# A change to a kernel

A Trainium2 kernel in Tile. Each change is traced through the code before it is run; then its result is given, and at the end why.

## The inputs

From the reference program:

~~~python
D_MODEL = 1024
BATCH = 1
SEQ = 128
DEPTH = 2
DEC_BATCH = 1
DEC_SEQ = 1024
PAST_LEN = 256
GRID_W = 64
ROPE_THETA = 10000.0
NORM_EPS = 1e-6
Q_BLOCK = 128
D_MIX = D_MODEL
BRANCH = D_MIX // 4
HEAD_DIM = 64
GQA_HEADS = BRANCH // HEAD_DIM
GQA_KV_HEADS = GQA_HEADS // 2
GLA_HEADS = 4
GLA_DV = BRANCH // GLA_HEADS
GLA_DK = GLA_DV // 2
GLA_LR = 16
GLA_TAU = 16.0
GLA_CHUNK = 64
MLA_HEADS = 4
MLA_V = BRANCH // MLA_HEADS
MLA_NOPE = 64
MLA_ROPE = 32
MLA_Q_RANK = 3 * D_MODEL // 16
MLA_KV_RANK = D_MODEL // 8
SSD_HEADS = 4
SSD_HEAD_DIM = BRANCH // SSD_HEADS
SSD_GROUPS = 2
SSD_STATE = 64
SSD_CONV = 5
SSD_CHUNK = 64
SSD_CONV_CH = BRANCH + 2 * SSD_GROUPS * SSD_STATE
PROJ_SIZES = (
    GQA_HEADS * HEAD_DIM, GQA_KV_HEADS * HEAD_DIM, GQA_KV_HEADS * HEAD_DIM, BRANCH,
    GLA_HEADS * GLA_DK, GLA_HEADS * GLA_DK, GLA_HEADS * GLA_DV, 2 * GLA_LR, BRANCH,
    MLA_Q_RANK, MLA_KV_RANK, MLA_ROPE, BRANCH,
    BRANCH, SSD_CONV_CH, 2 * SSD_HEADS,
)
~~~

The reference program's inputs, by name, type and shape:

~~~text
x_prompt: float32 [1, 128, 1024]
x_sample: float32 [1, 1024, 1024]
c: float32 [1, 1024]
cache_gqa_k: float32 [1, 2, 256, 2, 64]
cache_gqa_v: float32 [1, 2, 256, 2, 64]
cache_mla_ckv: float32 [1, 2, 256, 128]
cache_mla_krope: float32 [1, 2, 256, 32]
state_gla: float32 [1, 2, 2, 4, 32, 64]
state_ssd: float32 [1, 2, 2, 4, 64, 64]
c_ctx: float32 [1024]
w_ada: float32 [2, 1024, 3072]
b_ada: float32 [2, 3072]
norm_pre: float32 [2, 1024]
norm_post: float32 [2, 1024]
w_in: float32 [2, 1024, 2952]
w_out: float32 [2, 1024, 1024]
gqa_q_norm: float32 [2, 64]
gqa_k_norm: float32 [2, 64]
gla_w_gate: float32 [2, 2, 16, 128]
gla_b_gate: float32 [2, 2, 128]
gla_norm: float32 [2, 64]
mla_q_norm: float32 [2, 192]
mla_kv_norm: float32 [2, 128]
mla_w_uq: float32 [2, 192, 384]
mla_w_ukv: float32 [2, 128, 512]
ssd_conv_w: float32 [2, 5, 512]
ssd_conv_b: float32 [2, 512]
ssd_dt_bias: float32 [2, 2, 4]
ssd_a_log: float32 [2, 2, 4]
ssd_d: float32 [2, 4]
ssd_norm: float32 [2, 256]
~~~

## The kernel

This version passes the check below. Parts that the changes do not touch are left out, as marked.

~~~python
from contextlib import ExitStack
from itertools import chain, zip_longest
import concourse.bass as bass
import concourse.tile as tile
from concourse import mybir
from concourse._compat import with_exitstack
F32 = mybir.dt.float32
F32R = mybir.dt.float32r
I32 = mybir.dt.int32
AF = mybir.ActivationFunctionType
ALU = mybir.AluOpType
AX = mybir.AxisListType
PSUM = bass.MemoryType.PSUM
DRAM = bass.MemoryType.DRAM
L = 2
D = 1024
KD = 8
T = 9
TOK = T * 128
KT = 11
KEYS = KT * 128
WO_AT, WO_N = 5, 5
STEPS = (13, 19, 13, 25, 22, 20, 19, 0)
EPS = 1e-6
G_XBC, G_SM, G_LV, G_QK, G_GQA, G_MLA, G_MG = 0, 512, 808, 1320, 1832, 2344, 2696
PROJ = 2952
@with_exitstack
def hybrid_trunk_kernel(ctx: ExitStack, tc: tile.TileContext, a):
    nc = tc.nc
    pe, dve, act, pool, sp = nc.tensor, nc.vector, nc.scalar, nc.gpsimd, nc.sync
    const = ctx.enter_context(tc.tile_pool(name="const", bufs=1))
    vec = ctx.enter_context(tc.tile_pool(name="vec", bufs=1))
    dram = ctx.enter_context(tc.tile_pool(name="dram", bufs=1, space=DRAM))
    ps = ctx.enter_context(tc.tile_pool(name="ps", bufs=1, space=PSUM))
    def psA(name="psA"):
        return ps.tile([128, 512], F32, name=name, tag="A", bufs=2)
    def psB(name="psB"):
        return ps.tile([128, 512], F32, name=name, tag="B", bufs=2)
    def psC(name="psC"):
        return ps.tile([128, 512], F32, name=name, tag="C", bufs=1)
    def psD(name="psD"):
        return ps.tile([128, 512], F32, name=name, tag="D", bufs=3)
    flip = [0]
    def psAB(name="psP"):
        flip[0] ^= 1
        return psA(name) if flip[0] else psB(name)
    cc = const.tile([128, KD, 2], F32, name="cc")
    sp.dma_start(out=cc, in_=a["cc"])
    th0 = const.tile([128, KD, 2], F32, name="th0")
# ... lines 50 to 52 left out
    cch = const.tile([128, KD, 4], F32R, name="cch")
    dve.tensor_copy(cch[:, :, 0:2], cc)
    dve.tensor_tensor(out=cch[:, :, 2:4], in0=cc, in1=cch[:, :, 0:2], op=ALU.subtract)
    sel = const.tile([4, 2], F32, name="sel")
    sp.dma_start(out=sel, in_=a["sel"])
    mhalf = const.tile([128, 8], F32, name="mhalf")
    pool.memset(mhalf, -0.5)
    zero = const.tile([128, 1], F32, name="zero")
    pool.memset(zero, 0.0)
    pick = const.tile([128, 2, 2], F32, name="pick")
# ... lines 63 to 65 left out
    ident = const.tile([128, 128], F32, name="ident")
    identr = const.tile([128, 128], F32R, name="identr")
    tri = const.tile([128, 3, 128], F32, name="tri")
    TRI_F, TRI_B, ONES = (tri[:, i, :] for i in range(3))
    mask = tri.bitcast(I32)
    gcum = const.tile([128, 2, 131], F32, name="gcum")
    strict = const.tile([128, 2, 128], F32R, name="strict")
    bm = const.tile([128, 256], F32, name="bm")
    hm = const.tile([128, 4], F32, name="hm")
    def load_constants(pl):
        dve.tensor_copy(identr, ident)
        for x, name in ((tri, "tri"), (gcum, "gcum"), (bm, "bm"), (hm, "hm")):
            sp.dma_start(out=x, in_=a[name])
        st = pl.tile([128, 2, 128], F32, name="st")
        sp.dma_start(out=st, in_=a["strict"])
        dve.tensor_copy(strict, st)
    def scratch(name, shape):
        return dram.tile(shape, F32, name=name)
    def rstd(rs, ss, n, c):
        pool.tensor_scalar(out=rs, in0=ss, scalar1=1.0 / n, scalar2=EPS, op0=ALU.mult, op1=ALU.add)
        pool.tensor_tensor(out=rs, in0=rs, in1=mhalf[:, 0:c], op=ALU.pow)
    def bcast_row(dst, src):
        sp.dma_start(out=dst, in_=src.partition_broadcast(128))
    def ada_cols(p, k0, n, part, ac, sc, l):
        x = (ac if part == 1 else sc)[:, k0:k0 + n, :]
        bc = vec.tile([128, 2, KD], F32, name="bc", tag="bc", bufs=2)
        sp.dma_start(out=bc, in_=a["b_col"][l])
        dve.tensor_tensor(out=x, in0=p[:, 0:2 * n].rearrange("p (k r) -> p k r", r=2),
                          in1=bc[:, part, k0:k0 + n].unsqueeze(2).to_broadcast([128, n, 2]), op=ALU.add)
        if part == 1:
            np_c = vec.tile([128, KD], F32, name="np_c", tag="np_c", bufs=2)
            sp.dma_start(out=np_c, in_=a["norm_pre"][l])
            dve.scalar_tensor_tensor(out=x, in0=x, scalar=1.0, in1=np_c[:, k0:k0 + n].unsqueeze(2).to_broadcast([128, n, 2]),
                                     op0=ALU.add, op1=ALU.mult)
    def ada0(wpool, ac, sc, between):
        for n, (part, half) in enumerate(((1, 0), (0, 0), (1, 1), (0, 1))):
            o = part * D + half * 512
            p = psAB("ada")
            for k in range(KD):
                st = wpool.tile([128, 512], F32, name="ast", tag="ast", bufs=11)
                load = sp.dma_start(out=st, in_=a["w_ada"][0, k * 128:(k + 1) * 128, o:o + 512])
                hi = wpool.tile([128, 512], F32R, name="ahi", tag="ahi", bufs=4)
                act.copy(hi, st)
                lo = wpool.tile([128, 512], F32R, name="alo", tag="alo", bufs=4)
                (pool if k % 4 == 3 else dve).tensor_tensor(out=lo, in0=st, in1=hi, op=ALU.subtract)
                ada_rows(p, k, hi, lo)
            mod = wpool.tile([4, 512], F32, name="mod", tag="mod", bufs=2)
# ... lines 113 to 117 left out
    def ada_rows(p, k, hi, lo):
        pe.matmul(p[0:4, :], lhsT=cch[:, k, :], rhs=hi, start=(k == 0), stop=False, skip_group_check=True)
        pe.matmul(p[0:2, :], lhsT=cch[:, k, 0:2], rhs=lo, start=False, stop=(k == KD - 1), skip_group_check=True)
    def ada_put(mod, half, part, ac, sc, l):
        p = psD("adaT")
        for k in range(4):
            pe.matmul(p[:, 2 * k:2 * k + 2], lhsT=mod[:, k * 128:(k + 1) * 128], rhs=sel, start=(k == 0), stop=(k == 3),
                      skip_group_check=True)
        ada_cols(p, half * 4, 4, part, ac, sc, l)
    def ada_steps(l, parts, wpool, ac, sc, d_gate):
        for part, half in parts:
            o = part * D + half * 512
            acc = wpool.tile([128, 2, 512], F32, name="acc", tag="acc", bufs=1)
            for k in range(KD):
                st = wpool.tile([128, 512], F32, name="ast", tag="ast", bufs=2)
                sp.dma_start(out=st, in_=a["w_ada"][l, k * 128:(k + 1) * 128, o:o + 512])
                for r in range(2):
# ... lines 135 to 137 left out
                    elif r and part == 2:
                        pr = wpool.tile([128, 512], F32, name="pr", tag="pr", bufs=1)
# ... lines 140 to 145 left out
            if part == 2:
                gr = wpool.tile([2, 512], F32, name="gr", tag="gr", bufs=1)
# ... lines 148 to 159 left out
    PARTS = [(p, h) for p in (1, 0, 2) for h in range(2)]
    def mod_tiles(l):
        return (vec.tile([128, KD, 2], F32, name="ac", bufs=2), vec.tile([128, KD, 2], F32, name="sc", bufs=2),
                scratch(f"d_gate{l}", [2, D]))
    def make_xh(xt, xh, wk):
        ss = wk.tile([128, 1], F32, name="ss", tag="ss", bufs=2)
        rs = wk.tile([128, 1], F32, name="rs", tag="rs", bufs=2)
        act.activation(out=xh, in_=xt, func=AF.Square, accum_out=ss)
        rstd(rs, ss, D, 1)
        dve.tensor_scalar(out=xh, in0=xt, scalar1=rs, scalar2=None, op0=ALU.mult)
        return xh
    def make_h(l, xh, t, ac, sc, hh, hl, wk, hb):
        r = 0 if t == 0 else 1
        h32 = wk.tile([128, KD, 128], F32, name="h32", tag="h32", bufs=hb)
# ... lines 174 to 190 left out
    def load_w(src, n, wpool, tag="w", bufs=None):
        bufs = bufs or WB[0]
        st = wpool.tile([128, 512], F32, name=f"{tag}st", tag=f"{tag}st", bufs=WB[1] if tag == "w" else 2)
        loads.append(sp.dma_start(out=st[:, 0:n], in_=src).ins)
        hi = wpool.tile([128, 512], F32R, name=f"{tag}hi", tag=f"{tag}hi", bufs=bufs)
        dve.tensor_copy(hi[:, 0:n], st[:, 0:n])
        lo = wpool.tile([128, 512], F32R, name=f"{tag}lo", tag=f"{tag}lo", bufs=bufs)
        eng = pool if tag == "w" and WB[2] else dve
        WB[2] = WB[2] if WB[2] > 1 else 1 - WB[2]
        eng.tensor_tensor(out=lo[:, 0:n], in0=st[:, 0:n], in1=hi[:, 0:n], op=ALU.subtract)
        return hi, lo
    def mm3(p, pairs, first=True, last=True):
        n = len(pairs)
        for i, (lt, rh) in enumerate(pairs):
            pe.matmul(p, lhsT=lt, rhs=rh, start=(first and i == 0), stop=(last and i == n - 1))
    def proj_tok(l, hh, hl, wpool, off, n, consume, rows=iter(())):
        ws = [load_w(a["w_in"][l, k * 128:(k + 1) * 128, off:off + n], n, wpool) for k in range(KD)]
        next(rows, None)
        next(rows, None)
        for t in range(T):
            next(rows, None)
            p = psAB()
            s = slice(t * 128, (t + 1) * 128)
            pairs = [(k, x, i) for k in range(KD) for x, i in ((hh, 0), (hh, 1), (hl, 0))]
            if t < 2:
                pairs.sort(key=lambda z: z[1] is hl)
            pairs = [(x[:, k, s], ws[k][i][:, 0:n]) for k, x, i in pairs]
            mm3(p[:, 0:n], pairs)
            consume(t, p)
            for _ in range(2 - t % 2):
                next(steps_[0], None)
    def proj_T(l, hh, hl, wpool, off, nct, consume, after=None):
# ... lines 223 to 240 left out
    WB = [10, 3, 2]
    def x_rows(l, t):
        if l:
            return d_x[t * 128:(t + 1) * 128, :]
        return a["x_prompt"] if t == 0 else a["x_sample"][(t - 1) * 128:t * 128, :]
    SIDES = ("right", "left")
    hTp = ctx.enter_context(ExitStack())
    def open_h(l):
        p = hTp.enter_context(tc.tile_pool(name="hT", bufs=1, side=SIDES[0], reuse_waits="tile"))
        return (p.tile([128, KD, TOK], F32R, name="hh"), p.tile([128, KD, TOK], F32R, name="hl"))
# ... lines 251 to 254 left out
    wk0 = st0.enter_context(tc.tile_pool(name="wk0", bufs=1, side=SIDES[1], reuse_waits="tile"))
    def x_hat(t):
        xt = wk0.tile([128, D], F32, name="xt", tag="xt", bufs=2)
        sp.dma_start(out=xt, in_=x_rows(0, t))
        return make_xh(xt, wk0.tile([128, D], F32, name="xh", tag="xh", bufs=4), wk0)
    def open_first(l, st):
        return st.enter_context(tc.tile_pool(name=f"f{l}", bufs=1, side=SIDES[1], reuse_waits="tile"))
    xhs = {}
    fp = open_first(0, st0)
    with tc.tile_pool(name="wa", bufs=1, side=SIDES[1], reuse_waits="tile") as wa0:
        def between():
            sp.dma_start(out=ident, in_=a["ident"])
            xhs[0] = x_hat(0)
        ada_load = ada0(wa0, *mods[0][0:2], between)
    def first_rows():
        for t in range(T):
            for i in range(t, min(t + 3, T)):
                if i not in xhs:
                    xhs[i] = x_hat(i)
            make_h(0, xhs.pop(t), t, mods[0][0], mods[0][1], hh, hl, wk0, 2)
            yield
    below = ()
    for l in range(L):
# ... lines 278 to 284 left out
        d_gt = scratch(f"d_gt{l}", [4, 128, TOK])
# ... lines 286 to 289 left out
        hgn = vec.tile([128, 256], F32, name="hgn")
# ... lines 291 to 295 left out
        else:
            WB[:] = (8, 4, 1)
            wp = st1.enter_context(tc.tile_pool(name=f"w{l}", bufs=1, side=sd, reuse_waits="tile"))
        def cons_lv(t, p):
            vt = qk.tile([128, 768], F32, name="vv", tag=("QA0", "QB0")[t % 2]) if l else fp.tile([128, 768], F32, name="vv", tag="vv", bufs=2)
            vv, th = vt[:, 0:512], vt[:, 512:768]
            act.copy(vv[:, 0:256], p[:, 0:256])
            act.activation(out=th, in_=p[:, 256:512], func=AF.Tanh, scale=0.5)
            dve.scalar_tensor_tensor(out=th, in0=th, scalar=1.0, in1=p[:, 256:512], op0=ALU.add, op1=ALU.mult)
            pool.tensor_tensor(out=vv[:, 256:512], in0=th, in1=hgn, op=ALU.mult)
            sp.dma_start(out=d_tok[t, :, 0:512], in_=vv)
        with tc.issue_after(ada_load) if l == 0 else ExitStack():
            proj_tok(l, hh, hl, wp if l else fp, G_LV, 512, cons_lv, first_rows() if l == 0 else iter(()))
        with tc.issue_after(loads[-1]):
            if l == 0:
                load_constants(fp)
            g6 = vec.tile([128, 384], F32, name="g6")
            bcast_row(g6, a["g6"][l])
            gq = vec.tile([128, 192], F32, name="gq")
            bcast_row(gq, a["mla_q_norm"][l])
            gkv = vec.tile([128, 128], F32, name="gkv")
            bcast_row(gkv, a["mla_kv_norm"][l])
            dvec = vec.tile([128, 256], F32, name="dvec")
            bcast_row(dvec, a["ssd_d"][l])
            sng = vec.tile([128, 256], F32, name="sng")
            bcast_row(sng, a["ssd_norm"][l])
            dtb = vec.tile([128, 8], F32, name="dtb")
            bcast_row(dtb, a["dt_bias"][l])
            nea = vec.tile([128, 8], F32, name="nea")
# ... lines 325 to 327 left out
            cw = vec.tile([128, 4, 6], F32, name="cw")
            sp.dma_start(out=cw, in_=a["conv"][l])
            dve.tensor_scalar(out=cw, in0=cw, scalar1=0.5, scalar2=None, op0=ALU.mult)
            wg = vec.tile([33, 256], F32, name="wg")
# ... lines 332 to 335 left out
        lp = lps.enter_context(tc.tile_pool(name=f"lp{l}", bufs=1, side=op, reuse_waits="tile"))
        qT = lp.tile([128, 2, TOK], F32, name="qT")
        kT = lp.tile([128, KEYS], F32, name="kT")
        vg = lp.tile([128, KT, 128], F32, name="vg")
        qn = lp.tile([128, 2, TOK], F32, name="qn")
        qr = lp.tile([128, TOK], F32, name="qr")
        ckh = lp.tile([128, KEYS], F32R, name="ckh")
        ckl = lp.tile([128, KEYS], F32R, name="ckl")
        krt = lp.tile([128, KT, 32], F32, name="krt")
        dtv = lp.tile([128, T, 8], F32, name="dtv")
        av = lp.tile([128, T, 8], F32, name="av")
        avh = lp.tile([128, T, 8], F32R, name="avh")
        avl = lp.tile([128, T, 8], F32R, name="avl")
        ec = lp.tile([128, 216], F32, name="ec")
        wdt = lp.tile([128, 2, T, 4], F32, name="wdt")
        WB[:] = (8, 2, 2) if l + 1 < L else (8, 4, 2)
        with st1:
            if l + 1 < L:
                wp = st1.enter_context(tc.tile_pool(name=f"w{l}", bufs=1, side=sd, reuse_waits="tile"))
                mods[l + 1] = mod_tiles(l + 1)
                wa = st1.enter_context(tc.tile_pool(name=f"was{l}", bufs=1, side=sd, reuse_waits="tile"))
                steps_[0] = chain(ada_steps(l, PARTS[4:6] if l == 0 else (), wa, *mods[l]), ada_steps(l + 1, PARTS, wa, *mods[l + 1]))
            wks = ExitStack()
            wk = wks.enter_context(tc.tile_pool(name=f"wka{l}", bufs=1, side=sd, reuse_waits="tile"))
            lgl = wk.tile([128, T, 32], F32, name="lgl")
            def cons_sm(t, p):
                th = wk.tile([128, 256], F32, name="th", tag="th", bufs=2)
                act.activation(out=th, in_=p[:, 0:256], func=AF.Tanh, scale=0.5)
                dve.scalar_tensor_tensor(out=th, in0=th, scalar=1.0, in1=p[:, 0:256], op0=ALU.add, op1=ALU.mult)
                sp.dma_start(out=d_sz[t], in_=th)
                act.copy(lgl[:, t, :], p[:, 256:288])
                dve.tensor_tensor(out=dtv[:, t, :], in0=p[:, 288:296], in1=dtb, op=ALU.add)
            proj_tok(l, hh, hl, wp, G_SM, 296, cons_sm)
            def sm(name):
                return wk.tile([128, T, 8], F32, name=name)
# ... lines 371 to 398 left out
            glT = wk.tile([33, TOK], F32, name="glT")
# ... lines 400 to 405 left out
            for t0, n in ((0, 2), (2, 2), (4, 2), (6, 2), (8, 1)):
# ... lines 407 to 412 left out
                lx = wk.tile([128, 512], F32, name="lx", tag="lx", bufs=1)
                le = wk.tile([128, 512], F32, name="le", tag="le", bufs=1)
# ... lines 415 to 421 left out
            def gate_out(dst, ch, p):
                g = wk.tile([128, 384], F32, name="gg", tag="gg", bufs=2)
                act.activation(out=g, in_=p[:, 0:384], func=AF.Tanh, scale=0.5)
                dve.scalar_tensor_tensor(out=g, in0=g, scalar=1.0, in1=p[:, 0:384], op0=ALU.add, op1=ALU.mult)
                sp.dma_start(out=dst[:, ch * 384:(ch + 1) * 384], in_=g)
            proj_T(l, hh, hl, wp, G_MG, 2, lambda ct, ch, p: gate_out(d_gt[2 + ct], ch, p))
            wks.close()
            with tc.tile_pool(name=f"cv{l}", bufs=1, side=sd, reuse_waits="tile") as cv:
                xp = {}
                def cons_xbc(ct, ch, p):
                    if ch == 0:
                        x = xp[ct] = cv.tile([128, 1160], F32, name="xpad", tag="xpad", bufs=2)
                        pool.memset(x[:, 0:2], 0.0)
                        pool.memset(x[:, 130:134], 0.0)
                        pool.memset(x[:, 1158:1160], 0.0)
                        act.copy(x[:, 2:130], p[:, 0:128])
                        act.copy(x[:, 134:390], p[:, 128:384])
                    else:
                        act.copy(xp[ct][:, 6 + ch * 384:6 + (ch + 1) * 384], p[:, 0:384])
                def after_xbc(ct):
                    x = xp.pop(ct)
                    y = cv.tile([128, 1156], F32, name="yc", tag="yc", bufs=2)
# ... lines 444 to 453 left out
                    if ct < 3:
                        for t0, n in ((0, 3), (3, 3), (6, 3)):
# ... lines 456 to 460 left out
                            xs = cv.tile([128, 3, 128], F32, name="xs", tag="xs", bufs=2)
# ... lines 462 to 464 left out
            wk = wks.enter_context(tc.tile_pool(name=f"wkb{l}", bufs=1, side=sd, reuse_waits="tile"))
            def cons_gqa(t, p):
                kt = 0 if t == 0 else t + 2
                ropes = wk.tile([128, 192], F32, name="ropes", tag="ropes", bufs=2)
                sp.dma_start(out=ropes, in_=a["rope"][t * 128:(t + 1) * 128, :])
                act.copy(vg[:, kt, :], p[:, 384:512])
                sq = wk.tile([128, 384], F32, name="sq", tag="sq", bufs=2)
                act.activation(out=sq, in_=p[:, 0:384], func=AF.Square)
                ss = wk.tile([128, 6], F32, name="ss6", tag="ss6", bufs=2)
                dve.tensor_reduce(out=ss, in_=sq.rearrange("p (h d) -> p h d", d=64), axis=AX.X, op=ALU.add)
                rstd(ss, ss, 64, 6)
                z = wk.tile([128, 384], F32, name="z", tag="z", bufs=2)
                dve.tensor_tensor(out=z.rearrange("p (h d) -> p h d", d=64), in0=p[:, 0:384].rearrange("p (h d) -> p h d", d=64),
                                  in1=ss.unsqueeze(2).to_broadcast([128, 6, 64]), op=ALU.mult)
                pool.tensor_tensor(out=z, in0=z, in1=g6, op=ALU.mult)
                if t == 0:
                    act.dma_start(out=a["o_gqa_k"][l], in_=z[:, 256:384])
                    act.dma_start(out=a["o_gqa_v"][l], in_=vg[:, 0, :])
                r = wk.tile([128, 384], F32, name="r", tag="r", bufs=2)
# ... lines 484 to 497 left out
                act.copy(qT[:, :, t * 128:(t + 1) * 128], tp[:, 0:256].rearrange("p (a b) -> p a b", b=128))
                act.copy(kT[:, kt * 128:(kt + 1) * 128], tp[:, 256:384])
            proj_tok(l, hh, hl, wp, G_GQA, 512, cons_gqa)
            ck = wk.tile([128, 2, 128], F32, name="ck", tag="z", bufs=2)
            sp.dma_start(out=ck, in_=a["cache_k"][l].rearrange("(t p) c -> p t c", p=128))
            sp.dma_start(out=vg[:, 1:3, :], in_=a["cache_v"][l].rearrange("(t p) c -> p t c", p=128))
# ... lines 504 to 507 left out
            c1h = wk.tile([128, TOK], F32R, name="c1h")
            c1l = wk.tile([128, TOK], F32R, name="c1l")
            c2s = wk.tile([128, TOK], F32R, name="c2s")
            def cons_mla(t, p):
                kt = 0 if t == 0 else t + 2
                ropes = wk.tile([128, 192], F32, name="ropes", tag="ropes", bufs=2)
                sp.dma_start(out=ropes, in_=a["rope"][t * 128:(t + 1) * 128, :])
                z = wk.tile([128, 384], F32, name="z", tag="z", bufs=2)
                ss = wk.tile([128, 6], F32, name="ss6", tag="ss6", bufs=2)
# ... lines 517 to 527 left out
                r = wk.tile([128, 384], F32, name="r", tag="r", bufs=2)
# ... lines 529 to 548 left out
            cc2 = wk.tile([128, 2, 128], F32, name="ck", tag="z", bufs=2)
# ... lines 550 to 557 left out
            u2h = wp.tile([128, 512], F32R, name="whi", tag="whi", bufs=WB[0])
            u2 = wp.tile([128, 512], F32, name="wst", tag="wst", bufs=WB[1])
# ... lines 560 to 562 left out
            u2l = wp.tile([128, 512], F32R, name="wlo", tag="wlo", bufs=WB[0])
            pool.tensor_tensor(out=u2l[0:64, :], in0=u2[0:64, :], in1=u2h[0:64, :], op=ALU.subtract)
            for ch in range(3):
                s = slice(ch * 384, (ch + 1) * 384)
                rc = wk.tile([128, 384], F32, name="rc", tag="sq", bufs=2)
                sp.dma_start(out=rc, in_=a["ropeT"][0, :, s])
                rn = wk.tile([128, 384], F32, name="rn", tag="r", bufs=2)
                sp.dma_start(out=rn, in_=a["ropeT"][1, :, s])
                for ct in range(4):
# ... lines 572 to 579 left out
                    else:
                        z = wk.tile([128, 384], F32, name="z", tag="z", bufs=2)
# ... lines 582 to 585 left out
            KA, KB, QA, QB = [], [], [], []
            def qk_tiles(pl, i):
                KA.append(pl.tile([128, KEYS], F32R, name=f"KA{i}"))
                KB.append(pl.tile([98, KEYS], F32R, name=f"KB{i}"))
                QA.append(pl.tile([128, TOK], F32R, name=f"QA{i}"))
                QB.append(pl.tile([98, TOK], F32R, name=f"QB{i}"))
            qk = st2.enter_context(tc.tile_pool(name=f"qk{l}", bufs=1, side=op, reuse_waits="tile"))
            qk_tiles(qk, 0)
            mxp = st2.enter_context(tc.tile_pool(name=f"mxp{l}", bufs=1, side=op, reuse_waits="tile"))
            state = {}
            def maxima(sets, mpass, mr, psX=psA):
                qb = sets[3]
                mx = mxp.tile([128, T, 3], F32, name="mx", tag="mx", bufs=2)
                lt_m, rh_m = mpass
                for t in range(T):
# ... lines 601 to 611 left out
                    nm = mxp.tile([128, 4], F32, name="nm", tag="nm", bufs=2)
# ... lines 613 to 616 left out
                    m = mxp.tile([128, 4, 2], F32R, name="m", tag="m", bufs=2)
# ... lines 618 to 625 left out
            KC = [slice(o, o + 352) for o in range(0, KEYS, 352)]
            QC = [slice(o, o + 384) for o in range(0, TOK, 384)]
            def both(xs, ys):
                for _ in zip_longest(xs, ys):
                    yield
            def prep_gqa(h):
                kv = h // 2
                ka, kb, qa, qb = sets = KA[kv], KB[kv], QA[h % 2], QB[h % 2]
                r = slice(kv * 64, kv * 64 + 64)
                r2 = slice(64 - kv * 64, 128 - kv * 64)
                rq = slice((h % 2) * 64, (h % 2) * 64 + 64)
                rq2 = slice(64 - (h % 2) * 64, 128 - (h % 2) * 64)
                q = qT[:, h // 2, :]
                eng = pool if h else dve
                def rest():
                    for x in QC:
                        act.copy(qb[0:64, x], q[rq, x])
                        yield
                    if h % 2 == 0:
                        act.copy(kb[64:66, :], ONES[64:66, 0:1].to_broadcast([2, KEYS]))
                        for x in KC:
                            eng.tensor_tensor(out=kb[0:64, x], in0=kT[r, x], in1=ka[r, x], op=ALU.subtract)
                            yield
                if h % 2 == 0:
                    for x in KC:
                        act.copy(ka[r, x], kT[r, x])
                        act.copy(ka[r2, x], kT[r, x])
                        yield
                for x in QC:
                    act.copy(qa[rq, x], q[rq, x])
                    eng.tensor_tensor(out=qa[rq2, x], in0=q[rq, x], in1=qa[rq, x], op=ALU.subtract)
                    yield
                yield from both(maxima(sets, (qa, ka), 64, psA if h else psD), rest())
            def run_gqa(h):
                kv = h // 2
                if h % 2 == 0:
                    state["v"] = yield from v_tiles(vg, kv)
                    state["st"] = {}
                yield attend(h, [(KA[kv], QA[h % 2]), (KB[kv][0:66], QB[h % 2][0:66])], 64.0 ** -0.5, *state["v"], d_gt[kv], kv, state["st"])
            wk = wks.enter_context(tc.tile_pool(name=f"wkg{l}", bufs=1, side=sd, reuse_waits="tile"))
            mxs = prep_gqa(0)
            def cons_qk(ct, ch, p):
                if ct < 2:
                    g = wk.tile([128, 384], F32, name="gg", tag="gg", bufs=2)
                    act.copy(g, p[:, 0:384])
                    sp.dma_start(out=d_qk[ct, :, ch * 384:(ch + 1) * 384], in_=g)
                else:
                    gate_out(d_gt[ct - 2], ch, p)
                for _ in range(2):
                    next(mxs, None)
# ... lines 676 to 680 left out
        with ExitStack() as sta:
            sks = ExitStack()
            sk = sks.enter_context(tc.tile_pool(name=f"sk{l}", bufs=1, side=op, reuse_waits="tile"))
            nrm = sta.enter_context(tc.tile_pool(name=f"nrm{l}", bufs=1, side=sd, reuse_waits="tile"))
            at = sta.enter_context(tc.tile_pool(name=f"at{l}", bufs=1, side=sd, reuse_waits="tile"))
            qk_tiles(at, 1)
            def W(shape, name, bufs=1, dt=F32, tag=None):
                return sk.tile(shape, dt, name=name, tag=tag or name, bufs=bufs)
            def put_oT(kd, t, o):
                tp = psD("oT")
                for i in range(2):
                    pe.transpose(tp[:, i * 128:(i + 1) * 128], o[:, i * 128:(i + 1) * 128], ident)
                os_ = W([128, 2, 128], "s_oT", 2)
                act.copy(os_, tp[:, 0:256].rearrange("p (a b) -> p a b", b=128))
                sp.dma_start(out=d_oT[kd:kd + 2, :, t * 128:(t + 1) * 128].rearrange("a p c -> p a c"), in_=os_)
            def heads(x):
                return x.rearrange("p (h d) -> p h d", d=64)
# ... lines 698 to 700 left out
            def gla(d):
                S = W([128, 256], f"g_S{d}", 2)
                sp.dma_start(out=S, in_=a["st_gla"][l, d])
                for n, t in enumerate([*(range(T - 1, 0, -1) if d else range(1, T)), 0]):
                    last = n == T - 2
                    if t == 0:
                        S = None
# ... lines 708 to 715 left out
                    E = W([128, 131], f"g_E{d}")
# ... lines 717 to 738 left out
                    A = Az[d]
# ... lines 740 to 744 left out
                    if not last:
                        U = psD("U")
# ... lines 747 to 760 left out
                    S = Sn
# ... lines 762 to 782 left out
            def h_rows(t, d):
                return a["st_ssd"][l, d] if t == (T - 1 if d else 1) else d_hs[d, t]
            def ssd_states(d):
                Hs = [W([128, 256], f"d_H{d}{i}") for i in range(2)]
                H = Hs[0]
                sp.dma_start(out=H, in_=a["st_ssd"][l, d])
                pool.memset(Hs[1], 0.0)
                for t in [*(range(T - 1, 1, -1) if d else range(1, T - 1)), 0]:
# ... lines 791 to 795 left out
                    U = psD("dU")
# ... lines 797 to 809 left out
                    H = Hn
                    sp.dma_start(out=d_hs[d, t - 1 if d else t + 1], in_=H)
                    yield
            def ssd_out():
                for t in (0, 4, 5, 3, 6, 2, 7, 1, 8):
# ... lines 815 to 827 left out
                    for d, tr in enumerate((TRI_F, TRI_B)):
                        R = []
# ... lines 830 to 839 left out
                    DT = W([128, 4, 128], "d_DT")
# ... lines 841 to 886 left out
            wko = stk.enter_context(tc.tile_pool(name=f"wko{l}", bufs=1, side=op, reuse_waits="tile"))
            wo = st3.enter_context(tc.tile_pool(name=f"wo{l}", bufs=1, side=op, reuse_waits="tile"))
            wh, wl = [], []
            def load_wo(k):
                w = wo.tile([128, D], F32, name="wost", tag="wost", bufs=2)
                sp.dma_start(out=w, in_=a["w_out"][l, k * 128:(k + 1) * 128, :])
                if k < WO_N:
                    h, lo = (wo.tile([128, D], F32R, name=f"wo{x}{k}") for x in "hl")
                elif k == WO_N:
                    hl = lp.tile([128, 2, D], F32R, name="wohl", tag="qT")
                    h, lo = hl[:, 0, :], hl[:, 1, :]
                else:
                    h, lo = (lp.tile([128, D], F32R, name=f"wo{k}", tag=x) for x in (("ckh", "ckl"), ("qr", "kT"))[k - WO_N - 1])
                act.copy(h, w)
                (pool if k % 2 else dve).tensor_tensor(out=lo, in0=w, in1=h, op=ALU.subtract)
                wh.append(h)
                wl.append(lo)
            QBLK = ((0, 128, (0,)), (128, 512, tuple(range(1, KT))), (640, 512, tuple(range(1, KT))))
            def attend(h, spasses, scale, vh, vl, gate_rows, kd, st):
                for b, (q0, nq, kts) in enumerate(QBLK):
                    qs = slice(q0, q0 + nq)
                    po = psC("po")
                    for j, kt in enumerate(kts):
                        ks = slice(kt * 128, (kt + 1) * 128)
                        sp_ = psB("st")
                        for i, (kx, qx) in enumerate(spasses):
                            anchors["pe"] = pe.matmul(sp_[:, 0:nq], lhsT=kx[:, ks], rhs=qx[:, qs], start=(i == 0), stop=(i == len(spasses) - 1))
                        Ph = at.tile([128, 512], F32R, name="Ph", tag="Ph", bufs=5)
                        act.activation(out=Ph[:, 0:nq], in_=sp_[:, 0:nq], func=AF.Exp, scale=scale)
                        P = at.tile([128, 512], F32, name="P", tag="P", bufs=5)
                        anchors["act"] = act.activation(out=P[:, 0:nq], in_=sp_[:, 0:nq], func=AF.Exp, scale=scale)
                        Pl = at.tile([128, 512], F32R, name="Pl", tag="Pl", bufs=2)
                        anchors["pool" if j % 2 else "dve"] = (pool if j % 2 else dve).tensor_tensor(out=Pl[:, 0:nq], in0=P[:, 0:nq],
                                                                                                     in1=Ph[:, 0:nq], op=ALU.subtract)
                        last = j == len(kts) - 1
                        pe.matmul(po[0:65, 0:nq], lhsT=vh[:, kt, :], rhs=Ph[:, 0:nq], start=(j == 0), stop=False, skip_group_check=True)
                        pe.matmul(po[0:65, 0:nq], lhsT=vh[:, kt, :], rhs=Pl[:, 0:nq], start=False, stop=False, skip_group_check=True)
                        pe.matmul(po[0:64, 0:nq], lhsT=vl[:, kt, :], rhs=Ph[:, 0:nq], start=False, stop=last, skip_group_check=True)
                        if not last:
                            yield
                    if h % 2 == 0:
                        st[b] = nrm.tile([128, 512 if b else 128], F32, name=f"Ou{b}", tag=f"Ou{b}")
                    O = st[b]
                    i = h % 2
                    den = nrm.tile([1, 512], F32, name="den", tag="den", bufs=1)
                    act.copy(den[:, 0:nq], po[64:65, 0:nq])
                    sp.dma_start(out=d_den[kd, i, qs], in_=den[:, 0:nq])
                    act.copy(O[64 * i:64 * i + 64, 0:nq], po[0:64, 0:nq])
                    if i:
                        c = nq // 64
                        rc = nrm.tile([128, 8], F32, name="rc", tag="rc", bufs=2)
                        for j in range(2):
                            sp.dma_start(out=rc[64 * j:64 * j + 64, 0:c], in_=d_den[kd, j, qs].rearrange("(p c) -> p c", c=c))
                        dve.reciprocal(out=rc[:, 0:c], in_=rc[:, 0:c])
                        R = nrm.tile([128, 512], F32, name="R", tag="R", bufs=2)
                        for j in range(2):
                            sp.dma_start(out=d_rec[kd, j, qs].rearrange("(p c) -> p c", c=c), in_=rc[64 * j:64 * j + 64, 0:c])
                            sp.dma_start(out=R[64 * j:64 * j + 64, 0:nq], in_=d_rec[kd, j, qs].partition_broadcast(64))
                        g = nrm.tile([128, 512], F32, name="gt", tag="gt", bufs=2)
                        sp.dma_start(out=g[:, 0:nq], in_=gate_rows[:, qs])
                        dve.scalar_tensor_tensor(out=g[:, 0:nq], in0=O, scalar=0.5, in1=g[:, 0:nq], op0=ALU.mult, op1=ALU.mult)
                        pool.tensor_tensor(out=g[:, 0:nq], in0=g[:, 0:nq], in1=R[:, 0:nq], op=ALU.mult)
                        sp.dma_start(out=d_oT[kd, :, qs], in_=g[:, 0:nq])
                    yield
            def v_tiles(v, i):
                vh = at.tile([128, KT, 65], F32R, name="vh", tag="vh", bufs=2)
                vl = at.tile([128, KT, 64], F32R, name="vl", tag="vl", bufs=2)
                x = v[:, :, i * 64:(i + 1) * 64]
                dve.tensor_copy(vh[:, :, 64:65], ONES[:, 0:KT].unsqueeze(2))
                for k in (slice(0, 6), slice(6, KT)):
                    dve.tensor_copy(vh[:, k, 0:64], x[:, k])
                    dve.tensor_tensor(out=vl[:, k], in0=x[:, k], in1=vh[:, k, 0:64], op=ALU.subtract)
                    yield
                return vh, vl
            def prep_mla(h):
                pr, i = h // 2, h % 2
                ka, kb, qa, qb = KA[i], KB[i], QA[i], QB[i]
                if h == 0:
                    wu = at.tile([128, 512], F32, name="wu", tag="P", bufs=5)
                    wuhl = lp.tile([128, 2, TOK], F32R, name="wuhl", tag="qT")
                    wuh, wul = wuhl[:, 0, 0:512], wuhl[:, 1, 0:512]
                    sp.dma_start(out=wu, in_=a["w_ukv"][l])
                    dve.tensor_copy(wuh, wu)
                    pool.tensor_tensor(out=wul, in0=wu, in1=wuh, op=ALU.subtract)
                    state["w"] = wuh, wul
                    yield
                wuh, wul = state["w"]
                if pr == 0:
                    for t0, n in ((0, 4), (4, 4), (8, 3)):
# ... lines 976 to 979 left out
                        act.copy(ka[64:96, s], tp[0:32, 0:n * 128])
                        dve.tensor_tensor(out=ka[96:128, s], in0=tp[0:32, 0:n * 128], in1=ka[64:96, s], op=ALU.subtract)
                        yield
                if i == 0:
                    kn = state["kn"] = lp.tile([128, KEYS], F32, name="kn", tag="kT")
                    vm = state["vm"] = lp.tile([128, KT, 128], F32, name="vm", tag="vg")
                kn, vm = state["kn"], state["vm"]
                r = slice(i * 64, i * 64 + 64)
                rr = slice(h * 32, h * 32 + 32)
# ... lines 989 to 1000 left out
                def rest():
                    c = slice(256 + pr * 128, 384 + pr * 128)
                    for t0, n in ((0, 4), (4, 4), (8, 3)) if i == 0 else ():
                        p = psB("vm")
                        for j in range(n):
                            s = slice((t0 + j) * 128, (t0 + j + 1) * 128)
                            for m, (x, y) in enumerate(((ckh, wuh), (ckl, wuh), (ckh, wul))):
                                pe.matmul(p[:, j * 128:(j + 1) * 128], lhsT=x[:, s], rhs=y[:, c], start=(j + m == 0),
                                          stop=(j == n - 1 and m == 2), skip_group_check=True)
                        act.copy(vm[:, t0:t0 + n, :], p[:, 0:n * 128].rearrange("p (t c) -> p t c", c=128))
                        yield
                    for x in QC:
                        dve.tensor_tensor(out=qa[0:64, x], in0=qn[r, pr, x], in1=qb[0:64, x], op=ALU.subtract)
                        act.copy(qa[96:128, x], qr[rr, x])
                        dve.tensor_tensor(out=qa[64:96, x], in0=qr[rr, x], in1=qb[64:96, x], op=ALU.subtract)
# ... lines 1016 to 1024 left out
            def run_mla(h):
                pr, i = h // 2, h % 2
                if i == 0:
                    state["st"] = {}
                vh, vl = yield from v_tiles(state["vm"], i)
                yield attend(h, [(KA[i][0:96], QB[i][0:96]), (KA[i], QA[i]), (KB[i], QB[i])], 96.0 ** -0.5, vh, vl, d_gt[2 + pr], 6 + pr,
                             state["st"])
            anchors = {}
            def paced(steps):
                with ExitStack() as st:
                    for x in anchors.values():
                        st.enter_context(tc.issue_after(x.ins))
                    return next(steps, None)
            def weights():
                for k in range(KD):
                    load_wo(k)
                    yield
# ... lines 1042 to 1045 left out
                def nxt():
                    if n < 7:
                        f, g, h = heads_[n + 1]
                        yield from f(h)
                        for x in g(h):
                            box.append(x)
                            yield
# ... lines 1053 to 1081 left out
            def op_start(t):
                ot = wo.tile([128, KD, 128], F32, name="ot", tag="wost", bufs=2)
                if t % 2:
                    oo = (ot, *(qk.tile([128, KD, 128], F32R, name=f"o{x}", tag=f"{x}0") for x in ("QA", "QB")))
                else:
                    o = lp.tile([128, 2, KD, 128], F32R, name="ohl", tag="qn")
                    oo = (ot, o[:, 0], o[:, 1])
                px = (psA, psD)[t] if t < 2 else (psA if t % 2 else psB)
                pp = (px("op"), px("op"))
                op_part(t, slice(0, WO_N), pp, oo)
                return pp, oo
# ... lines 1093 to 1095 left out
        if True:
            wk = wko
            gn = [qk.tile([128, D], F32, name="gn0", tag="KB0"), lp.tile([128, D], F32, name="gn1", tag="vg")]
            npst = wk.tile([128, D], F32, name="npst", tag="h32")
# ... lines 1100 to 1103 left out
            for t in range(T):
# ... lines 1105 to 1110 left out
                y = qk.tile([128, D], F32, name="y", tag="KA0")
                ss = wk.tile([128, 2], F32, name="ss2", tag="ss2", bufs=2)
                for hf in range(2):
                    sq = wk.tile([128, 512], mybir.dt.bfloat16, name="sq", tag="sq")
                    act.activation(out=sq, in_=pp[hf], func=AF.Square, accum_out=ss[:, hf:hf + 1])
                rs = wk.tile([128, 1], F32, name="rs2", tag="rs2", bufs=2)
# ... lines 1117 to 1121 left out
                xt = qk.tile([128, D], F32, name="xt", tag="KB0")
                act.dma_start(out=xt, in_=x_rows(l, t))
                dve.tensor_tensor(out=y, in0=y, in1=xt, op=ALU.add)
                if l + 1 < L:
                    sp.dma_start(out=d_x[s, :], in_=y)
                    make_h(l + 1, make_xh(y, qk.tile([128, D], F32, name="xh", tag="KB0"), wk), t, mods[l + 1][0], mods[l + 1][1], hh, hl, wk, 1)
# ... lines 1128 to 1133 left out
def _constants(np):
# ... lines 1135 to 1137 left out
    gt = 1.0 - le
# ... lines 1139 to 1149 left out
    def rope(rot):
        nf = rot // 4
        inv = (np.float32(10000.0) ** (-np.arange(nf, dtype=np.float32) / np.float32(nf))).astype(np.float32)
        ang = np.stack([row[:, None] * inv, col[:, None] * inv], axis=1).astype(np.float64)
        c, s = np.cos(ang), np.sin(ang)
        c = np.stack([c, c], axis=2).reshape(1024, rot)
        s = np.stack([-s, s], axis=2).reshape(1024, rot)
        c = np.concatenate([np.ones((128, rot)), c]).astype(np.float32)
        s = np.concatenate([np.zeros((128, rot)), s]).astype(np.float32)
        return c, s
    c64, s64 = rope(64)
    c32, s32 = rope(32)
    return {
# ... lines 1163 to 1167 left out
        "sel": np.tile(np.eye(2, dtype=np.float32), (2, 1)),
# ... lines 1169 to 1171 left out
        "ropeT": np.stack([np.tile(c32.T, (4, 1)), np.tile(s32.T, (4, 1))]),
    }
def _layout(np, x):
# ... lines 1175 to 1186 left out
    at, off = {}, 0
    for n, s in zip(names, sizes):
        at[n] = np.arange(off, off + s)
# ... lines 1190 to 1192 left out
    o["g6"] = np.concatenate([np.tile(f["gqa_q_norm"], (1, 4)), np.tile(f["gqa_k_norm"], (1, 2))], axis=1)
    o["gla_norm"] = np.tile(f["gla_norm"], (1, 4))
# ... lines 1195 to 1224 left out
_OUTS = {
# ... lines 1226 to 1228 left out
def kernel(**inputs):
# ... lines 1230 to 1236 left out
    for name, v in _layout(_np, inputs).items():
        v = _np.ascontiguousarray(v)
        arrays[f"in_{name}_dram"] = v
        aps[name] = nc.dram_tensor(f"in_{name}_dram", v.shape, _mybir.dt.from_np(v.dtype), kind="ExternalInput").ap()
    for name, shape in _OUTS.items():
        aps[name] = nc.dram_tensor(f"{name}_dram", shape, F32, kind="ExternalOutput").ap()
# ... lines 1243 to 1253 left out
~~~

## The check

Each version is built for the chip and then run in the instruction-level simulator with its race detector on. The run must end, and the outputs must be finite and agree with the reference within bounds. A version can fail by a data race, a semaphore race, a deadlock, NaN or inf, wrong values, a read of memory that it has not written, or a refusal by the build. The simulator fills memory that was never written with NaN and refuses most reads of bytes that still belong to an earlier tile. Tile gives a tile its slot at its first write; tiles of one tag take their slots in the order in which the code first writes them, while other ready work may be reordered; a deadlock over slots is found when the kernel is built.

## Change 1, to the kernel above

~~~diff
--- before.py
+++ after.py
@@ -336,7 +336,7 @@
         lp = lps.enter_context(tc.tile_pool(name=f"lp{l}", bufs=1, side=op, reuse_waits="tile"))
         qT = lp.tile([128, 2, TOK], F32, name="qT")
         kT = lp.tile([128, KEYS], F32, name="kT")
-        vg = lp.tile([128, KT, 128], F32, name="vg")
+        vg = lp.tile([128, KT, 2, 65], F32, name="vg")
         qn = lp.tile([128, 2, TOK], F32, name="qn")
         qr = lp.tile([128, TOK], F32, name="qr")
         ckh = lp.tile([128, KEYS], F32R, name="ckh")
@@ -467,7 +467,7 @@
                 kt = 0 if t == 0 else t + 2
                 ropes = wk.tile([128, 192], F32, name="ropes", tag="ropes", bufs=2)
                 sp.dma_start(out=ropes, in_=a["rope"][t * 128:(t + 1) * 128, :])
-                act.copy(vg[:, kt, :], p[:, 384:512])
+                act.copy(vg[:, kt, :, 0:64], p[:, 384:512].rearrange("p (h d) -> p h d", d=64))
                 sq = wk.tile([128, 384], F32, name="sq", tag="sq", bufs=2)
                 act.activation(out=sq, in_=p[:, 0:384], func=AF.Square)
                 ss = wk.tile([128, 6], F32, name="ss6", tag="ss6", bufs=2)
@@ -479,7 +479,7 @@
                 pool.tensor_tensor(out=z, in0=z, in1=g6, op=ALU.mult)
                 if t == 0:
                     act.dma_start(out=a["o_gqa_k"][l], in_=z[:, 256:384])
-                    act.dma_start(out=a["o_gqa_v"][l], in_=vg[:, 0, :])
+                    act.dma_start(out=a["o_gqa_v"][l].rearrange("t (h d) -> t h d", d=64), in_=vg[:, 0, :, 0:64])
                 r = wk.tile([128, 384], F32, name="r", tag="r", bufs=2)
                 zs = z.rearrange("p (h x f) -> p h x f", x=2, f=16)
                 ws_ = sq.rearrange("p (h x f) -> p h x f", x=2, f=16)
@@ -500,7 +500,10 @@
             proj_tok(l, hh, hl, wp, G_GQA, 512, cons_gqa)
             ck = wk.tile([128, 2, 128], F32, name="ck", tag="z", bufs=2)
             sp.dma_start(out=ck, in_=a["cache_k"][l].rearrange("(t p) c -> p t c", p=128))
-            sp.dma_start(out=vg[:, 1:3, :], in_=a["cache_v"][l].rearrange("(t p) c -> p t c", p=128))
+            pool.memset(vg[:, :, :, 64:65], 1.0)
+            for t in range(2):
+                sp.dma_start(out=vg[:, 1 + t, :, 0:64],
+                             in_=a["cache_v"][l][t * 128:(t + 1) * 128, :].rearrange("p (h d) -> p h d", d=64))
             tp = psD("ckT")
             for i in range(2):
                 pe.transpose(tp[:, i * 128:(i + 1) * 128], ck[:, i, :], ident)
@@ -659,9 +662,8 @@
             def run_gqa(h):
                 kv = h // 2
                 if h % 2 == 0:
-                    state["v"] = yield from v_tiles(vg, kv)
                     state["st"] = {}
-                yield attend(h, [(KA[kv], QA[h % 2]), (KB[kv][0:66], QB[h % 2][0:66])], 64.0 ** -0.5, *state["v"], d_gt[kv], kv, state["st"])
+                yield attend(h, [(KA[kv], QA[h % 2]), (KB[kv][0:66], QB[h % 2][0:66])], 64.0 ** -0.5, vg, kv, d_gt[kv], kv, state["st"])
             wk = wks.enter_context(tc.tile_pool(name=f"wkg{l}", bufs=1, side=sd, reuse_waits="tile"))
             mxs = prep_gqa(0)
             def cons_qk(ct, ch, p):
@@ -902,7 +904,7 @@
                 wh.append(h)
                 wl.append(lo)
             QBLK = ((0, 128, (0,)), (128, 512, tuple(range(1, KT))), (640, 512, tuple(range(1, KT))))
-            def attend(h, spasses, scale, vh, vl, gate_rows, kd, st):
+            def attend(h, spasses, scale, v, vi, gate_rows, kd, st):
                 for b, (q0, nq, kts) in enumerate(QBLK):
                     qs = slice(q0, q0 + nq)
                     po = psC("po")
@@ -911,17 +913,10 @@
                         sp_ = psB("st")
                         for i, (kx, qx) in enumerate(spasses):
                             anchors["pe"] = pe.matmul(sp_[:, 0:nq], lhsT=kx[:, ks], rhs=qx[:, qs], start=(i == 0), stop=(i == len(spasses) - 1))
-                        Ph = at.tile([128, 512], F32R, name="Ph", tag="Ph", bufs=5)
-                        act.activation(out=Ph[:, 0:nq], in_=sp_[:, 0:nq], func=AF.Exp, scale=scale)
-                        P = at.tile([128, 512], F32, name="P", tag="P", bufs=5)
+                        P = at.tile([128, 512], F32, name="P", tag="P", bufs=6)
                         anchors["act"] = act.activation(out=P[:, 0:nq], in_=sp_[:, 0:nq], func=AF.Exp, scale=scale)
-                        Pl = at.tile([128, 512], F32R, name="Pl", tag="Pl", bufs=2)
-                        anchors["pool" if j % 2 else "dve"] = (pool if j % 2 else dve).tensor_tensor(out=Pl[:, 0:nq], in0=P[:, 0:nq],
-                                                                                                     in1=Ph[:, 0:nq], op=ALU.subtract)
                         last = j == len(kts) - 1
-                        pe.matmul(po[0:65, 0:nq], lhsT=vh[:, kt, :], rhs=Ph[:, 0:nq], start=(j == 0), stop=False, skip_group_check=True)
-                        pe.matmul(po[0:65, 0:nq], lhsT=vh[:, kt, :], rhs=Pl[:, 0:nq], start=False, stop=False, skip_group_check=True)
-                        pe.matmul(po[0:64, 0:nq], lhsT=vl[:, kt, :], rhs=Ph[:, 0:nq], start=False, stop=last, skip_group_check=True)
+                        pe.matmul(po[0:65, 0:nq], lhsT=v[:, kt, vi, :], rhs=P[:, 0:nq], start=(j == 0), stop=last)
                         if not last:
                             yield
                     if h % 2 == 0:
@@ -948,21 +943,11 @@
                         pool.tensor_tensor(out=g[:, 0:nq], in0=g[:, 0:nq], in1=R[:, 0:nq], op=ALU.mult)
                         sp.dma_start(out=d_oT[kd, :, qs], in_=g[:, 0:nq])
                     yield
-            def v_tiles(v, i):
-                vh = at.tile([128, KT, 65], F32R, name="vh", tag="vh", bufs=2)
-                vl = at.tile([128, KT, 64], F32R, name="vl", tag="vl", bufs=2)
-                x = v[:, :, i * 64:(i + 1) * 64]
-                dve.tensor_copy(vh[:, :, 64:65], ONES[:, 0:KT].unsqueeze(2))
-                for k in (slice(0, 6), slice(6, KT)):
-                    dve.tensor_copy(vh[:, k, 0:64], x[:, k])
-                    dve.tensor_tensor(out=vl[:, k], in0=x[:, k], in1=vh[:, k, 0:64], op=ALU.subtract)
-                    yield
-                return vh, vl
             def prep_mla(h):
                 pr, i = h // 2, h % 2
                 ka, kb, qa, qb = KA[i], KB[i], QA[i], QB[i]
                 if h == 0:
-                    wu = at.tile([128, 512], F32, name="wu", tag="P", bufs=5)
+                    wu = at.tile([128, 512], F32, name="wu", tag="P", bufs=6)
                     wuhl = lp.tile([128, 2, TOK], F32R, name="wuhl", tag="qT")
                     wuh, wul = wuhl[:, 0, 0:512], wuhl[:, 1, 0:512]
                     sp.dma_start(out=wu, in_=a["w_ukv"][l])
@@ -982,7 +967,8 @@
                         yield
                 if i == 0:
                     kn = state["kn"] = lp.tile([128, KEYS], F32, name="kn", tag="kT")
-                    vm = state["vm"] = lp.tile([128, KT, 128], F32, name="vm", tag="vg")
+                    vm = state["vm"] = lp.tile([128, KT, 2, 65], F32, name="vm", tag="vg") if pr else at.tile([128, KT, 2, 65], F32, name="vm0")
+                    pool.memset(vm[:, :, :, 64:65], 1.0)
                 kn, vm = state["kn"], state["vm"]
                 r = slice(i * 64, i * 64 + 64)
                 rr = slice(h * 32, h * 32 + 32)
@@ -1007,7 +993,7 @@
                             for m, (x, y) in enumerate(((ckh, wuh), (ckl, wuh), (ckh, wul))):
                                 pe.matmul(p[:, j * 128:(j + 1) * 128], lhsT=x[:, s], rhs=y[:, c], start=(j + m == 0),
                                           stop=(j == n - 1 and m == 2), skip_group_check=True)
-                        act.copy(vm[:, t0:t0 + n, :], p[:, 0:n * 128].rearrange("p (t c) -> p t c", c=128))
+                        act.copy(vm[:, t0:t0 + n, :, 0:64], p[:, 0:n * 128].rearrange("p (t h d) -> p t h d", h=2, d=64))
                         yield
                     for x in QC:
                         dve.tensor_tensor(out=qa[0:64, x], in0=qn[r, pr, x], in1=qb[0:64, x], op=ALU.subtract)
@@ -1026,8 +1012,7 @@
                 pr, i = h // 2, h % 2
                 if i == 0:
                     state["st"] = {}
-                vh, vl = yield from v_tiles(state["vm"], i)
-                yield attend(h, [(KA[i][0:96], QB[i][0:96]), (KA[i], QA[i]), (KB[i], QB[i])], 96.0 ** -0.5, vh, vl, d_gt[2 + pr], 6 + pr,
+                yield attend(h, [(KA[i][0:96], QB[i][0:96]), (KA[i], QA[i]), (KB[i], QB[i])], 96.0 ** -0.5, state["vm"], i, d_gt[2 + pr], 6 + pr,
                              state["st"])
             anchors = {}
             def paced(steps):
~~~

### Trace

1. The hunks in order:
 - `vg` in `lp` becomes `[128, KT, 2, 65]` F32.
 - `cons_gqa` copies V into `vg[:, kt, :, 0:64]`.
 - The `o_gqa_v` DMA reads that slice, with its DRAM side viewed as `t h d`.
 - A Pool memset writes 1.0 to column 64, and two DMAs load `cache_v` into kt 1 and 2.
 - `run_gqa` drops `v_tiles` and passes `vg, kv`.
 - `attend` takes `v, vi`. Tags `Ph` and `Pl` go, `P` has 6 buffers, and three F32R matmuls become one F32 matmul into `po`.
 - `v_tiles` is removed, and `wu` sits in tag `P` with `bufs=6`.
 - `vm` is `at` tile `vm0` for pr 0 and `lp` tag `vg` for pr 1, with a ones memset.
 - `rest` copies into `vm[:, t0:t0 + n, :, 0:64]`.
 - `run_mla` passes `state["vm"], i`.

2. Coverage of `vg`. `kt = 0 if t == 0 else t + 2` gives kt 0 at t=0, 3 at t=1, 6 at t=4 and 10 at t=8. The cache DMAs write kt 1 (rows 0 to 127) and kt 2 (rows 128 to 255). Each writes both heads, elements 0 to 63. The memset writes element 64 for all 11 kt and both heads. All 11 × 2 × 65 words are therefore written before head 0's first read in program order. Reader and writers use the same tile, so Tile supplies the semaphores.

3. Shapes. `p[:, 384:512]` as `(h d)` is [128, 2, 64], equal to its output. In `rest`, n=4 gives 512 columns as [128, 4, 2, 64]. The last trip, (8, 3), gives 384 columns as [128, 3, 2, 64] into kt 8 to 10. Every operand takes partitions from dim 0 and has at most three free dims. The output DMA has [128, 2, 64] on both sides. Pool touches only SBUF here, so its lack of a PSUM port does not matter.

4. Can the new matmul be encoded? `lhsT=v[:, kt, vi, :]` is 65 contiguous F32 words starting at word kt·130 + vi·65, a multiple of 4 bytes. `rhs=P[:, 0:nq]` is F32 with at most 512 columns, and both operands have 128 partitions. F32 operands on both sides already occur in `ada_put` with `mod` and `sel`. The output `po[0:65, 0:nq]` is 65 partitions of one 2 KiB bank. The Trainium skill's PSUM page gives 512 fp32 as the per-matmul limit, and nq=512 meets it exactly.

5. Accumulation flags. Block 0 has `kts=(0,)`: j=0 is both start and last, a lone group. Blocks 1 and 2 run j=0 with start, j=4 with neither, and j=9 with stop. Every trip writes the same 65 rows, so no smaller region is opened inside the group and dropping `skip_group_check` mixes no shapes. `psC` is one bank owned by `po`. Work interleaved at a `yield` uses other tiles and so other banks.

6. Values. Before, rows 0 to 63 gathered vh·Ph + vh·Pl + vl·Ph, and row 64 gathered the sum of Ph + Pl. Now they are v·P and the sum of P from full F32 operands. The softmax quotient is the same, less the old dropped term. Row 64 still feeds `den`, because the ones column is element 64 of each head. With vi=1, the slice covers words 65 to 129 of the kt row, whose last word is also a one.

7. Does the longer life of `vg` make a slot cycle? Formerly `v_tiles` copied V out, so `vg` was free early. Now the matmuls of GQA heads 2 and 3 read it throughout. The printed `nxt` shows `heads_[n + 1]` prepared beside head n, so `prep_mla(0)` is emitted while GQA head 3 still has matmuls to come. Had `vm` for pr 0 used tag `vg`, its first write would wait on later matmuls. The conditional sends pr 0 to `at` as `vm0`, which shares no slot with `vg`. That closes pr 0.

8. pr 1. `prep_mla(2)` is emitted beside MLA head 1. All GQA matmuls precede it in the code, so the memset that first writes `lp` tag `vg` waits only on earlier work. MLA head 1 holds `vm0`: `attend(...)` bound `state["vm"]` as an argument when `run_mla(1)` was entered, before `prep_mla(2)` rebinds the key. Heads 2 and 3 read the new tile. `gn1`, 4096 bytes in the same tag, is coded after the attention section and waits for head 3's matmuls, which are already emitted.

9. MLA ordering. `run_mla(0)` reads `state["vm"]` after `yield from f(h)` has drained `prep_mla(0)`, which yields from hidden lines; `rest` is partly hidden too. The printed copies cover kt 0 to 3, 4 to 7 and 8 to 10 when i is 0. Head 1 skips them through `if i == 0 else ()` and reuses the tile.

10. Generator protocol. `run_gqa` for odd h already yielded `attend(...)` alone, and now every call does. `box.append(x)` gets the generator without the `None` entries before it. The consumer of `box` and the start of head 0 are in left-out lines. The odd-head form shows that a single item is accepted for running heads. For head 0 this is not decidable from print.

11. The `P` ring. An activation writes each P and one matmul reads it, so a slot frees when that matmul completes. `wu` takes one ring turn; its readers are the DVE copy and the Pool subtract, emitted immediately after its DMA. Both `P` allocations say `bufs=6`. No wait points forward.

12. Anchors. Keys `pool` and `dve` are no longer set. `paced` iterates `anchors.values()`, so missing keys raise nothing there. What disappears is a same-engine ordering edge on DVE and Pool. Data waits are separate and remain, so this alters timing only. Among the waits removed with the deleted block are Ph to Pl, Pl to matmul, and v to vh and vl; the tiles Ph, Pl, vh and vl no longer exist. Exp to P to matmul replaces them.

13. Space. `vg` grows from 5632 to 5720 bytes, 88 bytes per partition, in `lp`. In `at`, Ph (10240), Pl (4096), vh (11440) and vl (11264) leave, 37040 bytes in all. One P buffer (2048) and `vm0` (5720) arrive, so `at` shrinks by 29272. The projection phase carries only the 88 bytes. Its full sum needs left-out lines, so it cannot be formed.

14. Weighing. The riskiest new access is the long read of `vg` by the GQA matmuls beside the MLA preparation. It is closed by `if pr else at.tile([128, KT, 2, 65], F32, name="vm0")`. The residual doubts are the hidden start of head 0 and 88 bytes in the projection phase. No printed line leads to a failure, so the forecast is that the version builds, ends and agrees with the reference.

Verdict before the run: it passes the check (chance of passing: 84 in 100).

### Result

The version passed the check. It also gave the right result on a Trainium2 chip.

## Why change 1 passed

A near version deadlocked:

~~~text
DeadlockException: Deadlock detected!
Tile vm_6888 (needed by I-6889, InstMemset from kernel.py::971) is waiting for a slot of tag 'vg' of pool 'lp0' (bufs=1); all of that tag's slots are held by vg_1065.
Tile gn0_8557 (needed by I-8561, InstDMACopy from kernel.py::1087) is waiting for a slot of tag 'KB0' of pool 'qk0' (bufs=1); all of that tag's slots are held by KB0_3696.
Tile vm_7038 (needed by I-7039, InstMatmult from kernel.py::994) is waiting for a slot of tag 'B' of pool 'ps' (bufs=2); all of that tag's slots are held by vm_6968, vm_7015.
[cut]
~~~

From that version to this one:

~~~diff
--- before.py
+++ after.py
@@ -968,5 +968,5 @@
                 if i == 0:
                     kn = state["kn"] = lp.tile([128, KEYS], F32, name="kn", tag="kT")
-                    vm = state["vm"] = lp.tile([128, KT, 2, 65], F32, name="vm", tag="vg")
+                    vm = state["vm"] = lp.tile([128, KT, 2, 65], F32, name="vm", tag="vg") if pr else at.tile([128, KT, 2, 65], F32, name="vm0")
                     pool.memset(vm[:, :, :, 64:65], 1.0)
                 kn, vm = state["kn"], state["vm"]
~~~

The weak point is the longer life of `vg`. The removed `v_tiles` copied V out at the start of a head pair; now `v[:, kt, vi, :]` makes every GQA matmul into `po` read `vg` itself. By `nxt`, head n+1 is prepared beside head n, so `prep_mla(0)` is coded, with its `pool.memset(vm...)`, before the last GQA matmuls.

The near version gave that `vm` `tag="vg"`, one slot. The message shows it: `vm_6888`, needed by the memset, waits for a slot held by `vg_1065`. It also shows both `B` slots held by `vm_6968` and `vm_7015`. Likely these are the `psB("vm")` tiles, whose `act.copy` into `vm` cannot run, while head 3's scores need later `psB("st")` tiles and its matmuls must finish before `vg` is released. The message does not name those matmuls. The `KB0` line for `gn0` is likely a consequence.

`if pr else at.tile([128, KT, 2, 65], F32, name="vm0")` gives the pr 0 tile its own slot, so the memset and copies wait on no later work. For pr 1 `tag="vg"` is safe, because all GQA reads are coded before `prep_mla(2)`. The deciding rule, one slot released only after its tile's last reader, with first writes of a tag in code order, is Tile's; the check states the code order, and the message confirms the held slot.

The trace in hindsight. Step 7 decided it: it named the wait of `vm` on later `vg` readers and the conditional that removes it, and step 8 closed pr 1. Step 13 is false: "vh (11440) and vl (11264) leave, 37040 bytes in all". Two buffers of 11 × 65 × 4 bytes are 5720, and of 11 × 64 × 4 bytes 5632, so 25688 bytes leave. Its "`at` shrinks by 29272" should be 17920. The direction holds. Steps 7 and 8 took the order of `heads_` from left-out lines; step 9 rested partly on hidden lines and step 10 left head 0's start open. The pass settles head 0's start and the 88 bytes.

To carry over. When a copy is removed so that later matmuls read the source tile directly, find every tile that reuses the source's tag and, where that tag has one slot, check that its first write is coded after the last of those matmuls, or that none of them depends on it or on work behind it, prefetched preparation of the next head included.
